# A change to a kernel

A Trainium2 kernel in raw Bass. Each change is traced through the code before it is run; then its result is given, and at the end why.

## The inputs

From the reference program:

~~~python
D_MODEL = 1024
BATCH = 1
SEQ = 512
DEPTH = 1
GRID_W = 64
HEAD_DIM = 64
A_HEADS = D_MODEL // (2 * HEAD_DIM)
A_KV_HEADS = A_HEADS // 4
A_WINDOW = 128
A_BLOCK = 128
B_HEADS = D_MODEL // (2 * HEAD_DIM)
B_KH_MAX = 8
B_KW = 16
D_FF = 4 * D_MODEL
EPS = 1e-6
A_WIDTH = A_HEADS * HEAD_DIM
A_KV_WIDTH = A_KV_HEADS * HEAD_DIM
B_WIDTH = B_HEADS * HEAD_DIM
IN_WIDTH = A_WIDTH + 2 * A_KV_WIDTH + 3 * B_WIDTH + 2 * D_MODEL
DEPTH_2 = 2
N_Q_HEADS = 8
N_KV_HEADS = 2
GQA_GROUP = N_Q_HEADS // N_KV_HEADS
ATTN_WIDTH = N_Q_HEADS * HEAD_DIM
KV_WIDTH = N_KV_HEADS * HEAD_DIM
N_CONV_GROUPS = 8
CONV_WIDTH = N_CONV_GROUPS * HEAD_DIM
MIX_WIDTH = ATTN_WIDTH + CONV_WIDTH
CONV_K = 3
WINDOW = 128
BLOCK = 128
D_FF_2 = 2816
NORM_EPS = 1e-6
Q_END = ATTN_WIDTH
K_END = Q_END + KV_WIDTH
V_END = K_END + KV_WIDTH
CB_END = V_END + CONV_WIDTH
CC_END = CB_END + CONV_WIDTH
CH_END = CC_END + CONV_WIDTH
IN_WIDTH_2 = CH_END
_drawn_inputs = setup_inputs
def setup_inputs(seed=0):
    out = dict(first_inputs(seed))
    for name, value in second_inputs(seed + 1).items():
        if name != "x":
            out[name + "_2"] = value
    return out
def setup_inputs(seed=0):
    import zlib
    import numpy as np
    out = dict(_drawn_inputs(seed))
    spreads = {}
    factors = {'norm_mix': 5.75,
     'b_gate': 21.407,
     'sink': 8.0,
     'rpb': 4.143,
     'attn_sink_2': 3.43,
     'norm_mlp': 6.297}
    for name, (base, spread) in spreads.items():
        noise = np.random.default_rng([zlib.crc32(name.encode()), seed]).standard_normal(out[name].shape)
        drawn = base * np.exp(spread * noise) if base else spread * noise
        out[name] = __import__('jax').numpy.asarray(drawn.astype(out[name].dtype))
    for name, factor in factors.items():
        out[name] = (out[name] * factor).astype(out[name].dtype)
    return out
~~~

## The kernel

This version passes the check below. Parts that the changes do not touch are left out, as marked.

~~~python
from contextlib import ExitStack
from dataclasses import dataclass
import numpy as np
from concourse import mybir
F32 = mybir.dt.float32
F32R = mybir.dt.float32r
ALU = mybir.AluOpType
ACT = mybir.ActivationFunctionType
AX_X = mybir.AxisListType.X
P = 128
TOKENS = 512
D_MODEL = 1024
HEAD = 64
HEADS = 8
KV_HEADS = 2
GROUP = HEADS // KV_HEADS
BLOCK = 128
BLOCKS = TOKENS // BLOCK
KT = D_MODEL // P
FF_CHUNK = 8
FF_RING = FF_CHUNK + 2
FF1_TILES = 4096 // P
FF2_TILES = 2816 // P
LAYERS_2 = 2
EPS = 1e-6
SCALE = HEAD ** -0.5
MASKED = 1e30
UNIT = KT * P
UNITS_HELD = 3
Z_RING = 5
WARMING = 11
GRID_W = 64
GRID_R = TOKENS // GRID_W
WIN_W = 16
BLOCK_C = BLOCK // GRID_R
SPAN_C = 2 * BLOCK_C
REL_C = 31
REL_PAD = (BLOCK_C - 1 + SPAN_C) * GRID_R
REL_ROWS = GRID_R * HEADS
FINAL = 8
HALF_BLOCK = BLOCK // 2
WINDOW_1 = [(max(0, i - 1) * BLOCK, (min(BLOCKS, i + 2) - max(0, i - 1)) * BLOCK) for i in range(BLOCKS)]
WINDOW_2 = [(max(0, i - 1) * BLOCK, (i + 1 - max(0, i - 1)) * BLOCK) for i in range(BLOCKS)]
WINDOW_B = [(0, BLOCK + HALF_BLOCK)] + [(i * BLOCK - HALF_BLOCK, 2 * BLOCK) for i in (1, 2)] + \
           [((BLOCKS - 1) * BLOCK - HALF_BLOCK, BLOCK + HALF_BLOCK)]
CHUNKS_V = [(j * BLOCK, BLOCK) for j in range(BLOCKS)]
CHUNKS_VB = [(0, HALF_BLOCK)] + [(j * BLOCK - HALF_BLOCK, BLOCK) for j in range(1, BLOCKS)] + \
            [(TOKENS - HALF_BLOCK, HALF_BLOCK)]
def whole_chunks(windows):
    return [[(s // BLOCK + c, c * BLOCK, BLOCK) for c in range(n // BLOCK)] for s, n in windows]
KEYS = {"a": WINDOW_1, "b": WINDOW_B, "c0": WINDOW_2, "c1": WINDOW_2}
CHUNKS = {"a": whole_chunks(WINDOW_1), "c0": whole_chunks(WINDOW_2), "c1": whole_chunks(WINDOW_2),
          "b": [[(i, 0, CHUNKS_VB[i][1]), (i + 1, CHUNKS_VB[i][1], CHUNKS_VB[i + 1][1])] for i in range(BLOCKS)]}
SINK = {"a": 0, "b": None, "c0": 1, "c1": 2}
BUFFERS = {"a": 1, "b": 1, "c0": 2, "c1": 2}
MIX_NORM = {"a": 0, "c0": 3, "c1": 6}
GAIN = {0: 0, 1: 1, 3: 4, 4: 5, 5: 6, 6: 7, 7: 8}
class Signal:
    def __init__(self, handle, step=1):
        self.s, self.step, self.value, self.at = handle, step, 0, {}
    def will(self, key):
        assert key not in self.at, key
        self.value += self.step
        self.at[key] = self.value
    def __getitem__(self, key):
        return self.at[key]
class Once:
    def __init__(self, engine):
        self.e, self.had = engine, {}
    def wait_ge(self, semaphore, value):
        if value > self.had.get(semaphore.name, 0):
            self.had[semaphore.name] = value
            self.e.wait_ge(semaphore, value)
# ... lines 74 to 82 left out
class Plan:
    SIGNALS = {
# ... lines 85 to 89 left out
        "norm_twice": ("norm_summed", "scaled_summed", "mean_part", "mean_mixed", "rooted", "rms_inv"),
        "norm_first": ("first_rooted", "rms_first"), "rescale": ("rescaled",),
        "stack": ("stacked_hi",), "stack_lo": ("stacked_lo",), "v_evac": (), "v_turn": ("turned", "v_copied"),
        "project": ("project_hi",), "project_lo": ("project_lo",),
        "gate": ("gated",), "merge_a": (), "merge_b": ("merged", "mg_hi", "mg_lo"), "residual": (),
        "relu": ("positive_squared", "act_hi", "act_lo"), "silu": ("silued",), "product": ("product", "act_hi", "act_lo"),
        "conv_c": (), "conv_h": ("conv_u",), "conv_own": ("conv_own",), "conv_earlier": ("conv_back_1", "conv_back_2"),
        "conv_b": ("conv_out",), "conv_hi": ("project_hi",), "conv_lo": ("project_lo",), "pad_conv": ("conv_padded",),
        "score": ("scored", "biased"), "mask_bias": ("bias_half", "bias_masked"), "softmax": ("sink_shift",),
        "exps": ("exped",), "turn": ("turned", "turn_copied"), "multiply": ("multiplied",),
        "normalise": ("row_total", "row_inv", "normalised"), "turn_out": ("turned", "y_hi"), "y_lo": ("y_lo",),
        "neg_sinks": ("neg_sinks",), "rel_bias": ("rel_spread",), "far_1": (), "far_2": (),
        "warm_root": (), "output": ("norm_summed", "rooted", "inverted"),
    }
    OF_SINKS = ("sink_shift", "row_total")
    def __init__(self, signals, units):
        self.sig, self.units, self.jobs = signals, units, []
        self.results, self.z_uses, self.banks = [], [], {}
        self.split_job, self.lo_by, self.unit_result = "split_v", {}, {}
        self.hidden, self.hidden_until = {}, []
        self.turns, self.values, self.scores, self.groups, self.chunks = [], [], [], {}, {}
        self.slot, self.beside = 0, []
        self.current, self.ready_results, self.pending_norm = 0, [], None
        self.h_last, self.x_result, self.phase_result = {}, {}, {}
    def add(self, job, key=(), r=None, z=None):
        self.jobs.append((job, key, r, z))
        for name in self.SIGNALS[job]:
            if name not in self.OF_SINKS or SINK[key[0]] is not None:
                self.sig[name].will(key)
        if r is not None and job not in ("k_step", "k_last"):
            self.sig["evacuated"].will(r)
    def value(self, name, key):
        return self.sig[name].s, self.sig[name].at[key]
    def later(self, slots, job, *key):
        self.beside.append((self.slot + slots, job, key))
        self.beside.sort(key=lambda step: step[0])
    def next_slot(self):
        while self.beside and self.beside[0][0] <= self.slot:
            self.run(*self.beside.pop(0)[1:])
        self.slot += 1
    def finish_beside(self):
        while self.beside:
            self.run(*self.beside.pop(0)[1:])
# ... lines 133 to 139 left out
        if job in ("turn", "turn_out", "v_turn"):
# ... lines 141 to 162 left out
    def z(self, name, key):
        self.z_uses.append((name, key))
        return len(self.z_uses) - 1
    def z_free(self, j):
        name, key = self.z_uses[j - Z_RING]
        return self.value(name, key)
    def split(self, u):
        self.lo_by[u] = f"w_added{u % UNITS_HELD}" if self.split_job == "split_g" else "w_lo_v"
        self.add(self.split_job, u)
        if self.split_job == "split_g":
            self.sig[self.lo_by[u]].will(u)
    def next_unit(self, r, slots=1):
        u = self.current
        self.unit_result[u] = r
        self.current += 1
        if u + UNITS_HELD < len(self.units):
            self.add("fetch", u + UNITS_HELD)
            self.later(slots, "split", u + UNITS_HELD)
    def result(self, unit, k_tiles, columns, source, bank=None):
        r = len(self.results)
        if bank is None:
            bank = (r if r < UNITS_HELD else r - 1) % 3
        self.results.append(Result(unit, k_tiles, columns, source, bank, self.banks.get(bank)))
        self.banks[bank] = r
        return r
    def steps(self, r, ks, slots=True):
        for k in ks:
            last = k == self.results[r].k_tiles - 1
            self.add("k_last" if last else "k_step", k, r)
            if last:
                self.sig["mm_done"].will(r)
            elif slots:
                self.next_slot()
    def dense(self, k_tiles, columns, source, closes_unit=True, bank=None):
        r = self.result(self.current, k_tiles, columns, source, bank)
        self.steps(r, range(k_tiles))
        if closes_unit:
            self.next_unit(r)
        self.next_slot()
        return r
    def dense_pair(self, k_tiles, source):
        pair = [self.result(self.current + n, k_tiles, 0, source) for n in range(2)]
        for r in pair:
            self.steps(r, range(k_tiles - 1))
        for r in pair:
            self.steps(r, [k_tiles - 1])
            self.next_unit(r, 0)
            self.next_slot()
        return pair
    def dense_h(self, s):
        if self.ready_results:
            return self.ready_results.pop(0)
        r = self.dense(KT, 0, ("h", s))
        self.h_last[s] = r
        if self.pending_norm is not None:
            self.norm(self.pending_norm)
            self.pending_norm = None
        return r
# ... lines 221 to 239 left out
    def norm(self, s):
        if s != 2:
            self.values.append(("rooted", s))
            self.add("norm", s, None, self.z("rms_inv", s))
            return
        self.values.append(("first_rooted", ()))
        self.turns.append(("norm_twice", s))
        self.add("norm_twice", s, None, (self.z("rooted", s), self.z("rms_inv", s)))
        self.later(12, "norm_first")
        for m in range(KT):
            self.later(16 + 4 * m, "rescale", m)
    def square(self, s, m):
        if m == 0:
            self.add("square_first", (s, m))
        else:
            self.add("square" if s > 0 else "square_zero", (s, m), None, self.z("square_sum", (s, m)))
    def norm_tile(self, s, m):
        self.add("h_tile", (s, m))
        self.square(s, m)
        if s == 2:
            if m == 0:
                self.add("scaled_first", (s, m))
            else:
                self.add("scaled", (s, m), None, self.z("scaled_sum", (s, m)))
    def output_norm_tile(self, m):
        if m < KT - 1:
            self.square(FINAL, m)
        else:
            self.add("square_last", (FINAL, m), None, self.z("norm_summed", FINAL))
        if m == KT - 2:
            self.add("warm_root")
    def stack(self, s, what):
        r = self.dense_h(s)
        self.add("stack", (s, what), r, self.z("stacked_lo", (s, what)))
        self.later(2, "stack_lo", s, what)
    def project_v(self, s, t, first):
        r = self.dense_h(s)
        starts = range(0, len(CHUNKS_V if t is None else CHUNKS_VB), 4)
        self.add("v_evac", (s, t), r, self.z("turned", (s, t, starts[-1])))
        for n, c in enumerate(starts):
            self.later(first + 2 * n, "v_turn", s, t, c)
    def project(self, s, what, t):
        r = self.dense_h(s)
        self.add("project", (what, t), r, self.z("project_lo", (what, t)))
        self.later(2, "project_lo", what, t)
    def qkv_gqa(self, s, after_v):
        self.stack(s, "k")
        self.project_v(s, None, after_v)
        for t in range(4):
            self.stack(s, t)
    def attend(self, name, first, period, delay):
        for i in range(BLOCKS):
            chunks = range(len(CHUNKS[name][i]))
            for g in range(2):
                at = first + period * (2 * i + g)
                for n in range(GROUP):
                    self.later(at + n, "score", name, i, g, n)
                for c in chunks:
                    self.later(at + delay + 2 * c, "turn", name, i, g, c)
                for c in chunks:
                    self.later(at + delay + 3 + 2 * c, "multiply", name, i, g, c)
            self.later(at + delay + 2 * len(chunks) + 5, "turn_out", name, i)
    def out_projection(self, source, s):
        for m in range(KT):
            self.residual(m, self.dense(KT, 0, source))
            self.norm_tile(s, m)
    def residual(self, m, r):
        self.add("residual", m, r)
        self.results[r].x_before = self.x_result.get(m)
        self.x_result[m] = r
# ... lines 310 to 339 left out
            for n in range(2):
                m = pair + n
                r = self.dense(4, n * P, ("y", "b"), closes_unit=n == 1)
                self.add("merge_b", m, r, self.z("mg_lo", m))
        self.out_projection(("mg",), 1)
        self.pending_norm = 1
    def second_mixer(self, layer):
        s, name = 3 + 3 * layer, f"c{layer}"
        self.phase_result[s] = len(self.results) - 1
        self.add("far_2", layer)
        self.add("pad_conv", layer)
        self.pending_norm = s
        self.qkv_gqa(s, 9)
        self.split_job = "split_g"
        self.attend(name, 5, 10, 11)
        for f in range(4):
            key = (layer, f)
            self.add("conv_c", key, self.dense_h(s))
            r = self.dense_h(s)
            self.add("conv_h", key, r, self.z("conv_u", key))
            self.later(3, "conv_own", *key)
            self.later(5, "conv_earlier", *key)
            r = self.dense_h(s)
            self.add("conv_b", key, r, self.z("project_lo", key))
            self.later(3, "conv_hi", *key)
# ... lines 365 to 389 left out
    def hidden_tile(self, s, t):
        key, place = (s, t), len(self.hidden)
        self.hidden[key] = place
        r = self.dense_h(s)
        if s == 1:
            self.add("relu", key, r, (self.z("positive_squared", key), self.z("act_lo", key)))
            return
        silu = self.z("silued", key), self.z("product", key)
        self.add("silu", key, r, silu)
        r = self.dense_h(s)
        self.add("product", key, r, (silu[1], self.z("act_lo", key)))
    def hidden_free(self, key):
        s, t = key
        place = self.hidden[key]
        return self.phase_result[s] if t < FF_RING else self.hidden_until[place - FF_RING]
# ... lines 405 to 417 left out
def half(n):
    return slice(HEAD * n, HEAD * n + HEAD)
def block(i):
    return slice(i * BLOCK, (i + 1) * BLOCK)
def by_column(ap):
    return ap.rearrange("p (r c) -> p c r", r=GRID_R)
def column_major(ap):
    return ap.rearrange("p (c r) -> p c r", r=GRID_R)
def place(name, h):
    return h if name == "b" else 2 * (h % GROUP) + h // GROUP
def value_head(name, h):
    return h if name == "b" else h // GROUP
def two_blocks(nc, dram, out):
    stack = ExitStack()
    with stack:
        def sbuf(name, shape, dt=F32, on=stack):
            return on.enter_context(nc.sbuf_tensor(name, shape, dt))
        def signal(name, step=1):
            return Signal(stack.enter_context(nc.semaphore(name)), step)
        identity = sbuf("identity", [P, P])
        ones = sbuf("ones", [P, P])
# ... lines 439 to 442 left out
        gains = sbuf("gains", [P, 10, KT])
# ... lines 444 to 461 left out
        rms_inv = sbuf("rms_inv", [P, TOKENS])
# ... lines 463 to 497 left out
            out_q2 = sbuf("out_q2", [P, TOKENS], F32, on)
            probs_2 = sbuf("probs_2", [P, 3, GROUP, 2 * BLOCK], F32, on)
            cv_hi = sbuf("cv_hi", [P, 4, TOKENS], F32R, on)
            cv_lo = sbuf("cv_lo", [P, 4, TOKENS], F32R, on)
            conv_c = sbuf("conv_c", [P, TOKENS], F32, on)
            conv_y = sbuf("conv_y", [P, TOKENS], F32, on)
            conv_u = sbuf("conv_u", [P, TOKENS + 2], F32, on)
            far_2 = sbuf("far_2", [P, HEADS, 2 * BLOCK], F32, on)
        far_1 = x[:, 0:6, :].rearrange("p a b -> p (a b)").rearrange("p (h n) -> p h n", h=HEADS)
        bank = [stack.enter_context(nc.psum_tensor(f"bank{i}", [P, TOKENS], F32)) for i in range(8)]
        dense_bank, score_bank, turn_bank, value_bank = bank[0:4], bank[3:5], bank[5:7], bank[7]
        names = dict.fromkeys(name for of in Plan.SIGNALS.values() for name in of)
        signals = {name: signal(name) for name in [*names, "mm_done", "evacuated", "ones_set", "eps_set", "rel_cleared", "spread", "rms_spread", "output_done"]}
        landed = [signal(f"w_landed{i}", 16) for i in range(UNITS_HELD)]
        first_landed = [signal(f"first_landed{q}", 16) for q in range(KT)]
        x_landed = [signal(f"x_landed{m}", 16) for m in range(KT)]
        x_back = [signal(f"x_back{m}", 16) for m in range(KT)]
        in_landed = {name: signal(f"{name}_landed", 16) for name in
                     ("gains", "identity", "far_1", "sinks", "gate_bias", "conv_w", "far_2", "rel", "bias")}
        signals["rel_kept"] = signal("rel_kept", 16)
        for i in range(UNITS_HELD):
            signals[f"w_added{i}"] = signal(f"w_added{i}", 16)
        out_stored = signal("out_stored", 16)
        units = plan_units(dram)
        plan = Plan(signals, units)
        jobs = plan.all()
        done = plan.value
# ... lines 525 to 550 left out
        def product_pairs(name, h):
            if name == "b":
                return [(qb[:, h, :], kb_hi[:, h, :]), (qb[:, h, :], kb_lo[:, h, :])]
            kv = h // GROUP
            return [(queries[name][:, h, :], keys_hi[name][:, kv, :]), (queries[name][:, h, :], keys_lo[name][:, kv, :])]
        def scores_need(name, h):
            return ("project_lo", ("qb", h // 2)) if name == "b" else ("stacked_lo", (MIX_NORM[name], h % GROUP))
        def values_need(name):
            return ("v_copied", (0, 3, 4)) if name == "b" else ("v_copied", (MIX_NORM[name], None, 0))
# ... lines 560 to 564 left out
        def turn_freed(n):
            job, key = plan.turns[n]
            if job == "norm_twice":
                return done("mean_mixed", key)
            return done({"v_turn": "v_copied", "turn": "turn_copied", "turn_out": "y_lo"}[job], key)
        def score_free(n):
            if n < 2:
                return done("evacuated", UNITS_HELD)
            return done("biased", plan.scores[n - 2])
        def stats(t, i, g):
            return t[:, i % 2, 4 * g:4 * g + 4]
        def by_place(t, name, i, g):
            first, step = place(name, 4 * g), place(name, 4 * g + 1) - place(name, 4 * g)
            return t[:, i % 2, first:first + 3 * step + 1:step]
        def x_is(s, m):
            if s == 0:
                return x_landed[m].s, 16
            return done("evacuated", x_of[s, m])
        x_of = {}
        for job, key, r, _ in jobs:
# ... lines 585 to 588 left out
        def stack_copies(s, what):
            name = name_of[s]
            q, k_hi, k_lo = queries[name], keys_hi[name], keys_lo[name]
            if what == "k":
                return ([(kv, k_hi[half(to), kv, :]) for kv in range(KV_HEADS) for to in range(2)],
                        [(kv, k_hi[half(kv), kv, :], k_lo[half(to), kv, :]) for kv in range(KV_HEADS) for to in range(2)])
            tile = [q[:, what, :], q[:, GROUP + what, :]]
            return ([(n, tile[n][half(n), :]) for n in range(2)],
                    [(n, tile[n][half(n), :], tile[n][half(1 - n), :]) for n in range(2)])
        def project_copies(key):
            what, t = key
            if what == "qb":
                return ([(n, qb[half(n), 2 * t + n, :]) for n in range(2)],
                        [(n, qb[half(n), 2 * t + n, :], qb[half(1 - n), 2 * t + n, :]) for n in range(2)])
            return ([(n, kb_hi[half(to), 2 * t + n, :]) for n in range(2) for to in range(2)],
                    [(n, kb_hi[half(n), 2 * t + n, :], kb_lo[half(to), 2 * t + n, :]) for n in range(2) for to in range(2)])
        def first_part(q):
            return slice(P * q, P * q + P)
        def gate_buffer(n):
            if n < KT:
                return (square_sum, gates_a)[n % 2][:, :]
            return gates_b[:, n % 2, :]
        def h_gain(s, m):
            return gain_product[:, m:m + 1] if s == 2 else gains[:, GAIN[s], m:m + 1]
        def tensor_program(engine):
# ... lines 614 to 617 left out
            for job, key, r, zs in jobs:
# ... lines 619 to 675 left out
                elif job == "turn_out":
                    name, i = key
                    at = turn_at[job, key]
                    pe.wait_ge(*done("normalised", key))
                    pe.wait_ge(*turn_freed(at - 2))
                    for t in range(4):
                        turn = engine.transpose(turn_bank[at % 2][:, t * P:(t + 1) * P], out_q_of[BUFFERS[name]][:, t * P:(t + 1) * P], identity[:, :])
                    turn.then_inc(signals["turned"].s, 1)
                elif job == "v_turn":
                    s, t, c0 = key
                    part = (CHUNKS_V if t is None else CHUNKS_VB)[c0:c0 + 4]
                    at = turn_at[job, key]
                    pe.wait_ge(*done("evacuated", v_result[s, t]))
                    pe.wait_ge(in_landed["identity"].s, 16)
                    if at >= 2:
                        pe.wait_ge(*turn_freed(at - 2))
                    for n, (start, rows) in enumerate(part):
                        turn = engine.transpose(turn_bank[at % 2][0:rows, n * P:(n + 1) * P], z[v_buffer[s, t] % Z_RING][:, start:start + rows], identity[:, :])
                    turn.then_inc(signals["turned"].s, 1)
                elif job in ("norm", "norm_twice"):
                    s = key
                    pe.wait_ge(signals["ones_set"].s, 1)
                    at = value_at[("rooted", s) if job == "norm" else ("first_rooted", ())]
                    if at > 0:
                        pe.wait_ge(*done(*plan.values[at - 1]))
                    pe.wait_ge(*done("square_sum", (s, KT - 1)))
                    engine.matmul(value_bank[:, :], ones[:, :], square_sum[:, :], start=True, stop=True).then_inc(signals["norm_summed"].s, 1)
                    if job == "norm_twice":
                        at = turn_at[job, s]
                        pe.wait_ge(*turn_freed(at - 2))
                        pe.wait_ge(*done("scaled_sum", (s, KT - 1)))
                        engine.matmul(turn_bank[at % 2][:, :], ones[:, :], scaled_sum[:, :], start=True, stop=True).then_inc(signals["scaled_summed"].s, 1)
                elif job == "output":
                    pe.wait_ge(*done(*plan.values[-1]))
                    pe.wait_ge(*done("square_sum", (FINAL, KT - 2)))
                    for b in range(BLOCKS):
                        engine.matmul(value_bank[:, b:b + 1], square_sum[:, block(b)], ones[:, 0:1], start=b == 0, stop=False, skip_group_check=True)
                    pe.wait_ge(*done("squared", (FINAL, KT - 1)))
                    for b in range(BLOCKS):
                        summed = engine.matmul(value_bank[:, b:b + 1], z[zs[0] % Z_RING][:, block(b)], ones[:, 0:1], start=False, stop=True, skip_group_check=True)
                    summed.then_inc(signals["norm_summed"].s, 1)
                    pe.wait_ge(*done("biased", plan.scores[-1]))
                    for b in range(BLOCKS):
                        pe.wait_ge(signals["spread"].s, b + 1)
                        engine.matmul(score_bank[0][:, block(b)], ones[:, :], z[zs[1] % Z_RING][:, block(b)],
                                      start=b == 0, stop=True, skip_group_check=True).then_inc(signals["rms_spread"].s, 1)
        v_result, v_buffer = {}, {}
        for job, key, r, zs in jobs:
            if job == "v_evac":
                v_result[key], v_buffer[key] = r, zs
        def scalar_program(engine):
            act = Once(engine)
            act.wait_ge(signals["eps_set"].s, 1)
            engine.activation(root_ready[:, :], eps_col[:, :], ACT.Copy)
            def buffer(j):
                if j >= Z_RING:
                    act.wait_ge(*plan.z_free(j))
                return z[j % Z_RING][:, :]
            def square(key, to, m, event, scale=1.0):
                act.wait_ge(*x_is(*key))
                engine.activation(to, x[:, m, :], ACT.Square, scale=scale).then_inc(event.s, 1)
            for job, key, r, zs in jobs:
                if job == "split_first":
                    act.wait_ge(first_landed[key].s, 16)
                    engine.activation(all_hi[:, :, first_part(key)], all_raw[:, :, first_part(key)], ACT.Copy).then_inc(signals["first_hi"].s, 1)
                elif job in ("split_v", "split_g"):
                    u = key
                    s, width = u % UNITS_HELD, units[u][1]
                    act.wait_ge(landed[s].s, 16 * (u // UNITS_HELD))
                    act.wait_ge(*done("mm_done", plan.unit_result[u - UNITS_HELD]))
                    engine.activation(w_hi[s][:, 0:width], w_raw[s][:, 0:width], ACT.Copy).then_inc(signals["w_hi"].s, 1)
                    if job == "split_g":
                        act.wait_ge(*done("w_hi", u))
                        engine.activation(w_lo[s][:, 0:width], w_hi[s][:, 0:width].bitcast(F32), ACT.Copy, scale=-1.0).then_inc(signals["w_minus"].s, 1)
                elif job == "h_tile":
                    s, m = key
                    act.wait_ge(*x_is(s, m))
                    act.wait_ge(in_landed["gains"].s, 16)
                    if s > 0:
                        act.wait_ge(*done("mm_done", h_until[s]))
                    if s == 2:
                        act.wait_ge(*done("gain_product", ()))
                    engine.activation(h_hi[:, m, :], x[:, m, :], ACT.Copy, scale=h_gain(s, m)).then_inc(signals["h_hi"].s, 1)
                elif job == "square_first":
                    s, m = key
                    if s > 0:
                        act.wait_ge(*done("norm_summed", s - 1))
                    square(key, square_sum[:, :], m, signals["squared"])
                elif job in ("square", "square_zero", "square_last"):
# ... lines 765 to 831 left out
                elif job == "relu":
# ... lines 833 to 838 left out
                    act.wait_ge(*done("mm_done", plan.hidden_free(key)))
                    engine.activation(act_hi[:, place_, :], squared, ACT.Copy).then_inc(signals["act_hi"].s, 1)
                elif job == "silu":
                    act.wait_ge(*done("evacuated", r))
                    act.wait_ge(*plan.z_free(zs[1]))
                    engine.activation(z[zs[1] % Z_RING][:, :], z[zs[0] % Z_RING][:, :], ACT.Silu).then_inc(signals["silued"].s, 1)
                elif job == "product":
                    act.wait_ge(*done("product", key))
                    act.wait_ge(*done("mm_done", plan.hidden_free(key)))
                    engine.activation(act_hi[:, plan.hidden[key] % FF_RING, :], z[zs[1] % Z_RING][:, :], ACT.Copy).then_inc(signals["act_hi"].s, 1)
                elif job == "exps":
                    name, i, g = key
# ... lines 851 to 863 left out
                elif job == "turn":
# ... lines 865 to 867 left out
                    if n >= 2:
                        act.wait_ge(*done("multiplied", plan.chunks[BUFFERS[name]][n - 2]))
                    engine.activation(turned_of[BUFFERS[name]][0:rows, n % 2, :], turn_bank[at % 2][0:rows, :], ACT.Copy).then_inc(signals["turn_copied"].s, 1)
                elif job == "turn_out":
                    name, i = key
                    act.wait_ge(*done("turned", key))
                    engine.activation(y_hi_of[name][:, :, block(i)], turn_bank[turn_at[job, key] % 2][:, :].rearrange("p (t n) -> p t n", t=4),
                                      ACT.Copy).then_inc(signals["y_hi"].s, 1)
                elif job == "warm_root":
                    act.wait_ge(signals["eps_set"].s, 1)
                    engine.activation(root_ready[:, :], eps_col[:, :], ACT.Sqrt)
                elif job == "output":
                    act.wait_ge(*done("norm_summed", FINAL))
                    engine.activation(token_root[:, :], value_bank[:, 0:BLOCKS], ACT.Sqrt, bias=eps_col[:, :], scale=1 / D_MODEL).then_inc(signals["rooted"].s, 1)
        h_until, conv_buffer, merge_result = {}, {}, {}
        for s in range(1, FINAL):
            h_until[s] = plan.h_last[s - 1]
        for job, key, r, zs in jobs:
            if job == "conv_b":
                conv_buffer[key] = zs
            elif job == "merge_a":
                merge_result[key] = r
            elif job == "merge_b":
                merge_result[KT + key] = r
        def stats_before(name, i):
            if i >= 2:
                return name, i - 2
            return {"a": None, "b": ("a", i + 2), "c0": ("b", i + 2), "c1": ("c0", i + 2)}[name]
        def vector_program(engine):
            v = Once(engine)
            engine.memset(ones[:, :], 1.0).then_inc(signals["ones_set"].s, 1)
            engine.memset(eps_col[:, :], EPS).then_inc(signals["eps_set"].s, 1)
            def scale_out(r, to, s, view=None):
                src, scale = dense_bank[plan.results[r].bank][:, :], rms_inv[:, :]
                if view is not None:
                    src, scale, to = view(src), view(scale), column_major(to)
                v.wait_ge(*done("rms_inv", s))
                v.wait_ge(*done("mm_done", r))
                engine.tensor_tensor(to, src, scale, ALU.mult).then_inc(signals["evacuated"].s, 1)
            def buffer(j):
                if j >= Z_RING:
                    v.wait_ge(*plan.z_free(j))
                return z[j % Z_RING][:, :]
            def rest(lo, value, hi, event):
                engine.tensor_tensor(lo, value, hi.bitcast(F32), ALU.subtract).then_inc(signals[event].s, 1)
            for job, key, r, zs in jobs:
# ... lines 914 to 985 left out
                    engine.tensor_tensor(x[:, key, :], dense_bank[plan.results[r].bank][:, :], gate_buffer(key), ALU.mult).then_inc(signals["evacuated"].s, 1)
# ... lines 987 to 1070 left out
                elif job == "normalise":
# ... lines 1072 to 1080 left out
                    if out_before(name, i):
                        v.wait_ge(*done("turned", out_before(name, i)))
                    v.wait_ge(*done("multiplied", (name, i, 1, len(CHUNKS[name][i]) - 1)))
                    heads = lambda ap: ap.rearrange("p (h d) -> p h d", d=HEAD)
                    engine.tensor_tensor(heads(to[:, :]), heads(value_bank[:, :]), inverse.unsqueeze(2).broadcast_to([P, HEADS, HEAD]),
                                         ALU.mult).then_inc(signals["normalised"].s, 1)
                elif job == "y_lo":
                    name, i = key
                    v.wait_ge(*done("y_hi", key))
                    rest(y_lo_of[name][:, :, block(i)], turn_bank[turn_at["turn_out", key] % 2][:, :].rearrange("p (t n) -> p t n", t=4),
                         y_hi_of[name][:, :, block(i)], "y_lo")
                elif job == "output":
                    v.wait_ge(*done("rooted", FINAL))
                    engine.reciprocal(token_inv[:, :], token_root[:, :]).then_inc(signals["inverted"].s, 1)
                    spread = buffer(zs[1])
                    v.wait_ge(in_landed["identity"].s, 16)
                    v.wait_ge(*done("inverted", FINAL))
                    for b in range(BLOCKS):
                        engine.tensor_scalar(spread[:, block(b)], identity[:, :], token_inv[:, b:b + 1], None, ALU.mult).then_inc(signals["spread"].s, 1)
                    v.wait_ge(signals["rms_spread"].s, BLOCKS)
                    for m in range(KT):
                        v.wait_ge(*x_is(FINAL, m))
                        engine.scalar_tensor_tensor(x[:, m, :], x[:, m, :], gains[:, 9, m:m + 1], score_bank[0][:, :],
                                                    ALU.mult, ALU.mult).then_inc(signals["output_done"].s, 1)
        stack_buffer, project_buffer, first_rescaled = {}, {}, None
        for job, key, r, zs in jobs:
            if job == "stack":
                stack_buffer[key] = zs
            elif job == "project":
                project_buffer[key] = zs
            elif job == "rescale":
                first_rescaled = max(q for q, result in enumerate(plan.results) if result.source[:2] == ("act", 1))
        def factor(r):
            return 0.5 if plan.results[r].source[0] == "act" and plan.results[r].source[1] > 1 else 1.0
        def out_before(name, i):
            if i > 0:
                return name, i - 1
            return {"a": None, "b": ("a", BLOCKS - 1), "c0": None, "c1": ("c0", BLOCKS - 1)}[name]
        def gpsimd_program(engine):
            pool = Once(engine)
            for job, key, r, zs in jobs:
                if job == "split_g":
                    s, width = key % UNITS_HELD, units[key][1]
                    pool.wait_ge(*done("w_minus", key))
                    engine.dma_start(w_lo[s][:, 0:width].bitcast(F32), w_raw[s][:, 0:width], accum_op=ALU.add).then_inc(signals[f"w_added{s}"].s, 16)
                elif job in ("square", "scaled"):
                    scaled = job == "scaled"
                    to = (scaled_sum if scaled else square_sum)[:, :]
                    name = "scaled_squared" if scaled else "squared"
                    pool.wait_ge(*done(name, key))
                    if key[1] > 1:
                        pool.wait_ge(*done("scaled_sum" if scaled else "square_sum", (key[0], key[1] - 1)))
                    engine.tensor_tensor(to, to, z[zs % Z_RING][:, :], ALU.add).then_inc(signals["scaled_sum" if scaled else "square_sum"].s, 1)
                elif job == "rel_bias":
                    rel_in, rel_out = (z[j % Z_RING] for j in zs)
                    for j in zs:
                        pool.wait_ge(*plan.z_free(j))
                    for i in range(GRID_R):
                        engine.dma_start(rel_in[i * HEADS:(i + 1) * HEADS, 0:GRID_R * REL_C].rearrange("h (a b) -> h a b", a=GRID_R),
                                         dram["rpb"][:, GRID_R - 1 - i:2 * GRID_R - 1 - i, :]).then_inc(in_landed["rel"].s, 16)
                    engine.memset(rel_out[0:REL_ROWS, 0:REL_PAD], 0.0).then_inc(signals["rel_cleared"].s, 1)
                    pad = GRID_R * GRID_R
                    pool.wait_ge(in_landed["rel"].s, 16 * GRID_R)
                    pool.wait_ge(signals["rel_cleared"].s, 1)
                    engine.tensor_scalar(rel_out[0:REL_ROWS, pad:pad + REL_C * GRID_R].rearrange("p (d r) -> p d r", r=GRID_R),
                                         rel_in[0:REL_ROWS, 0:GRID_R * REL_C].rearrange("p (r d) -> p d r", r=GRID_R),
                                         1 / SCALE, 0.0, ALU.mult, ALU.add).then_inc(signals["rel_spread"].s, 1)
                    pool.wait_ge(*done("rel_kept", ()))
                    for c in range(BLOCK_C):
                        off = (BLOCK_C - 1 - c) * GRID_R
                        engine.dma_start(rel_bias[c * GRID_R:(c + 1) * GRID_R, :, :],
                                         dram["rel_scratch"].rearrange("(r h) x -> r h x", h=HEADS)[:, :, off:off + 2 * BLOCK]).then_inc(in_landed["bias"].s, 16)
                elif job == "mask_bias":
# ... lines 1154 to 1156 left out
                    heads = lambda t, a, b: t[:, 4 * g:4 * g + 4, :].rearrange("p h (j r) -> p h j r", r=GRID_R)[:, :, a:b, :]
                    pool.wait_ge(in_landed["bias"].s, 16 * BLOCK_C)
                    if i == 0:
                        pool.wait_ge(*done("multiplied", ("a", BLOCKS - 1, 1, len(CHUNKS["a"][BLOCKS - 1]) - 1)))
                    else:
                        pool.wait_ge(*done("biased", ("b", i - 1, g, GROUP - 1)))
                    for (a, b), sign, base, event in ((lower, 1, GRID_R - 1, "bias_half"), (upper, -1, (WIN_W - 1) * GRID_R, "bias_masked")):
                        in_place = i == 1 and sign < 0
                        if sign < 0:
                            pool.wait_ge(*done("bias_half", key))
                        engine.affine_select(out=heads(masked_bias, a - first, b - first),
                                             in_=heads(masked_bias, a, b) if in_place else heads(rel_bias, a, b),
                                             compare_op=ALU.is_ge, fill=-MASKED, base=base + sign * GRID_R * a,
                                             pattern=[[0, 4], [sign * GRID_R, b - a], [0, GRID_R]], channel_multiplier=-sign).then_inc(signals[event].s, 1)
                elif job == "merge_b":
                    m = key
                    pool.wait_ge(*done("merged", m))
                    engine.dma_start(x[:, m, :], dram["x"][m * P:(m + 1) * P, :]).then_inc(x_back[m].s, 16)
                elif job == "conv_h":
                    layer, f = key
                    pool.wait_ge(*done("evacuated", r))
                    if f > 0:
                        pool.wait_ge(*done("conv_back_2", (layer, f - 1)))
                    engine.tensor_tensor(conv_u[:, 2:TOKENS + 2], z[zs % Z_RING][:, :], conv_c[:, :], ALU.mult).then_inc(signals["conv_u"].s, 1)
                elif job == "conv_b":
                    pool.wait_ge(*done("evacuated", r))
                    pool.wait_ge(*done("conv_back_2", key))
                    engine.tensor_tensor(z[zs % Z_RING][:, :], z[zs % Z_RING][:, :], conv_y[:, :], ALU.mult).then_inc(signals["conv_out"].s, 1)
        def sync_program(engine):
            sp = Once(engine)
            def fetch(u):
                s, (src, width) = u % UNITS_HELD, units[u]
                if u < 2 * UNITS_HELD:
                    sp.wait_ge(*done("first_lo", KT - 1))
                else:
                    sp.wait_ge(*done(plan.lo_by[u - UNITS_HELD], u - UNITS_HELD))
                engine.dma_start(w_raw[s][:, 0:width], src).then_inc(landed[s].s, 16)
            engine.dma_start(gains[:, :, :], dram["gains"]).then_inc(in_landed["gains"].s, 16)
            for m in range(KT):
                engine.dma_start(x[:, m, :], dram["x"][m * P:(m + 1) * P, :]).then_inc(x_landed[m].s, 16)
# ... lines 1197 to 1201 left out
            for job, key, r, zs in jobs:
                if job == "fetch":
                    fetch(key)
                elif job == "rel_bias":
                    sp.wait_ge(*done("rel_spread", ()))
                    engine.dma_start(dram["rel_scratch"], z[zs[1] % Z_RING][0:REL_ROWS, 0:REL_PAD]).then_inc(signals["rel_kept"].s, 16)
                elif job == "far_1":
                    sp.wait_ge(*done("h_lo", (0, KT - 1)))
                    sp.wait_ge(*done("squared", (0, KT - 1)))
                    engine.dma_start(far_1, dram["far_1"]).then_inc(in_landed["far_1"].s, 16)
                elif job == "far_2":
                    sp.wait_ge(*done("mm_done", plan.phase_result[3 + 3 * key]))
                    engine.dma_start(far_2[:, :, :], dram["far_2"]).then_inc(in_landed["far_2"].s, 16)
                elif job == "output":
                    for m in range(KT):
                        sp.wait_ge(signals["output_done"].s, m + 1)
                        engine.dma_start(out[m * P:(m + 1) * P, :], x[:, m, :]).then_inc(out_stored.s, 16)
            engine.wait_ge(out_stored.s, 16 * KT)
        programs = stack.enter_context(nc.Block())
        programs.tensor(tensor_program)
        programs.vector(vector_program)
        programs.scalar(scalar_program)
        programs.gpsimd(gpsimd_program)
        programs.sync(sync_program)
def plan_units(dram):
    units = []
    def column_tiles(w, tiles):
        units.extend((w[t].rearrange("p k n -> p (k n)"), w.shape[2] * w.shape[3]) for t in tiles)
    def down(w, chunk, size):
        for m in range(KT):
            src = w[m, :, chunk * FF_CHUNK:chunk * FF_CHUNK + size, :].rearrange("p k n -> p (k n)")
            units.append((src, size * P))
    def mlp(ups, w_down, n_tiles):
        n_chunks = -(-n_tiles // FF_CHUNK)
        done = 0
        for c in range(n_chunks):
            size = min(FF_CHUNK, n_tiles - c * FF_CHUNK)
            until = min(n_tiles, c * FF_CHUNK + size + 1)
            for t in range(done, until):
                for w in ups:
                    column_tiles(w, [t])
            done = until
            down(w_down, c, size)
# ... lines 1245 to 1259 left out
def tiled(w, width=P, columns=None, rows=None):
    if rows is not None:
        w = w[rows]
    if columns is not None:
        w = w[:, columns]
    k, n = w.shape
    return np.ascontiguousarray(w.reshape(k // P, P, n // width, width).transpose(2, 1, 0, 3))
def head_order():
    return np.concatenate([np.arange(HEAD) + HEAD * h for m in range(GROUP) for h in (m, m + GROUP)])
def distances():
    query = np.arange(BLOCK)[:, None]
    both = np.abs(query + BLOCK - np.arange(3 * BLOCK)[None, :])
    past = query + BLOCK - np.arange(2 * BLOCK)[None, :]
    slopes = 2.0 ** -(np.arange(HEADS) + 1.0)[None, :, None] / SCALE
    return ((-slopes * np.where(both <= BLOCK, both, MASKED)[:, None, :]).astype(np.float32),
            (-slopes * np.where((past >= 0) & (past < BLOCK), past, MASKED)[:, None, :]).astype(np.float32))
def kernel(**inputs):
# ... lines 1277 to 1295 left out
    both = lambda f, w: np.stack([f(w[layer]) for layer in range(LAYERS_2)])
    column = lambda g: g.reshape(-1, P).T
    gains = [a["norm_mix"][0], a["norm_mlp"][0], a["norm_final"]]
# ... lines 1299 to 1323 left out
    dram = {name: nc.dram_tensor(f"{name}_dram", v.shape, mybir.dt.from_np(v.dtype), kind="ExternalInput").ap()
            for name, v in arrays.items()}
    dram["rel_scratch"] = nc.dram_tensor("rel_scratch_dram", (GRID_R * HEADS, REL_PAD), F32, kind="Internal").ap()
    out = nc.dram_tensor("out_dram", (D_MODEL, TOKENS), F32, kind="ExternalOutput").ap()
# ... lines 1328 to 1331 left out
~~~

## The check

Each version is built for the chip and then run in the instruction-level simulator with its race detector on. The run must end, and the outputs must be finite and agree with the reference within bounds. A version can fail by a data race, a semaphore race, a deadlock, NaN or inf, wrong values, a read of memory that it has not written, or a refusal by the build. The simulator fills memory that was never written with NaN and refuses most reads of bytes that still belong to an earlier tile.

## Change 1, to the kernel above

~~~diff
--- before.py
+++ after.py
@@ -29,6 +29,7 @@
 UNITS_HELD = 3
 Z_RING = 5
 WARMING = 11
+BY_POOL = 2
 GRID_W = 64
 GRID_R = TOKENS // GRID_W
 WIN_W = 16
@@ -99,7 +100,7 @@
         "exps": ("exped",), "turn": ("turned", "turn_copied"), "multiply": ("multiplied",),
         "normalise": ("row_total", "row_inv", "normalised"), "turn_out": ("turned", "y_hi"), "y_lo": ("y_lo",),
         "neg_sinks": ("neg_sinks",), "rel_bias": ("rel_spread",), "far_1": (), "far_2": (),
-        "warm_root": (), "output": ("norm_summed", "rooted", "inverted"),
+        "warm_root": (), "output": ("norm_summed", "rooted", "inverted", "root_copied"),
     }
     OF_SINKS = ("sink_shift", "row_total")
     def __init__(self, signals, units):
@@ -349,7 +350,7 @@
         self.add("far_2", layer)
         self.add("pad_conv", layer)
         self.pending_norm = s
-        self.qkv_gqa(s, 9)
+        self.qkv_gqa(s, 12)
         self.split_job = "split_g"
         self.attend(name, 5, 10, 11)
         for f in range(4):
@@ -507,7 +508,7 @@
         bank = [stack.enter_context(nc.psum_tensor(f"bank{i}", [P, TOKENS], F32)) for i in range(8)]
         dense_bank, score_bank, turn_bank, value_bank = bank[0:4], bank[3:5], bank[5:7], bank[7]
         names = dict.fromkeys(name for of in Plan.SIGNALS.values() for name in of)
-        signals = {name: signal(name) for name in [*names, "mm_done", "evacuated", "ones_set", "eps_set", "rel_cleared", "spread", "rms_spread", "output_done"]}
+        signals = {name: signal(name) for name in [*names, "mm_done", "evacuated", "ones_set", "eps_set", "rel_cleared", "spread", "rms_spread", "gained", "output_done", "output_done_g"]}
         landed = [signal(f"w_landed{i}", 16) for i in range(UNITS_HELD)]
         first_landed = [signal(f"first_landed{q}", 16) for q in range(KT)]
         x_landed = [signal(f"x_landed{m}", 16) for m in range(KT)]
@@ -879,6 +880,10 @@
                 elif job == "output":
                     act.wait_ge(*done("norm_summed", FINAL))
                     engine.activation(token_root[:, :], value_bank[:, 0:BLOCKS], ACT.Sqrt, bias=eps_col[:, :], scale=1 / D_MODEL).then_inc(signals["rooted"].s, 1)
+                    for m in range(BY_POOL):
+                        engine.activation(x[:, m, :], x[:, m, :], ACT.Copy, scale=gains[:, 9, m:m + 1]).then_inc(signals["gained"].s, 1)
+                    act.wait_ge(signals["rms_spread"].s, BLOCKS)
+                    engine.activation(rms_inv[:, :], score_bank[0][:, :], ACT.Copy).then_inc(signals["root_copied"].s, 1)
         h_until, conv_buffer, merge_result = {}, {}, {}
         for s in range(1, FINAL):
             h_until[s] = plan.h_last[s - 1]
@@ -1098,7 +1103,7 @@
                     for b in range(BLOCKS):
                         engine.tensor_scalar(spread[:, block(b)], identity[:, :], token_inv[:, b:b + 1], None, ALU.mult).then_inc(signals["spread"].s, 1)
                     v.wait_ge(signals["rms_spread"].s, BLOCKS)
-                    for m in range(KT):
+                    for m in range(BY_POOL, KT):
                         v.wait_ge(*x_is(FINAL, m))
                         engine.scalar_tensor_tensor(x[:, m, :], x[:, m, :], gains[:, 9, m:m + 1], score_bank[0][:, :],
                                                     ALU.mult, ALU.mult).then_inc(signals["output_done"].s, 1)
@@ -1168,6 +1173,11 @@
                                              in_=heads(masked_bias, a, b) if in_place else heads(rel_bias, a, b),
                                              compare_op=ALU.is_ge, fill=-MASKED, base=base + sign * GRID_R * a,
                                              pattern=[[0, 4], [sign * GRID_R, b - a], [0, GRID_R]], channel_multiplier=-sign).then_inc(signals[event].s, 1)
+                elif job == "output":
+                    pool.wait_ge(*done("root_copied", FINAL))
+                    for m in range(BY_POOL):
+                        pool.wait_ge(signals["gained"].s, m + 1)
+                        engine.tensor_tensor(x[:, m, :], x[:, m, :], rms_inv[:, :], ALU.mult).then_inc(signals["output_done_g"].s, 1)
                 elif job == "merge_b":
                     m = key
                     pool.wait_ge(*done("merged", m))
@@ -1213,8 +1223,11 @@
                     sp.wait_ge(*done("mm_done", plan.phase_result[3 + 3 * key]))
                     engine.dma_start(far_2[:, :, :], dram["far_2"]).then_inc(in_landed["far_2"].s, 16)
                 elif job == "output":
-                    for m in range(KT):
-                        sp.wait_ge(signals["output_done"].s, m + 1)
+                    for m in (2, 3, 0, 4, 5, 1, 6, 7):
+                        if m < BY_POOL:
+                            sp.wait_ge(signals["output_done_g"].s, m + 1)
+                        else:
+                            sp.wait_ge(signals["output_done"].s, m - BY_POOL + 1)
                         engine.dma_start(out[m * P:(m + 1) * P, :], x[:, m, :]).then_inc(out_stored.s, 16)
             engine.wait_ge(out_stored.s, 16 * KT)
         programs = stack.enter_context(nc.Block())
~~~

### Trace

1. The diff, hunk by hunk.
- `BY_POOL = 2`: new constant.
- `SIGNALS["output"]` gains `root_copied`: one new semaphore, one `will` at the output job's key.
- `qkv_gqa(s, 9)` becomes `qkv_gqa(s, 12)`: the `v_turn` of layers c0 and c1 is scheduled three slots later; this touches `plan.turns`, `turn_bank`, the `z` ring, `turned`, `v_copied`.
- New semaphores `gained` and `output_done_g`.
- ScalarE output job: scales `x[:, 0]` and `x[:, 1]` in place, then copies `score_bank[0]` (bank 3) into `rms_inv`.
- VectorE output loop runs m = 2..7 and still reads `score_bank[0]`.
- GpSimd output job: multiplies `x[:, 0]` and `x[:, 1]` by `rms_inv`.
- Sync stores in the order 2, 3, 0, 4, 5, 1, 6, 7 with new wait values.

2. Legality and space. Three semaphores are added; the total cannot be formed, since lines 85 to 89 are left out, but the printed names and the `landed` groups come to roughly a hundred against 256 per core. The GpSimd operands `x` and `rms_inv` are both SBUF. ScalarE may read PSUM. A `Copy` with a per-partition `scale` pointer has the form of the `h_tile` line, `scale=h_gain(s, m)`, and `gains[:, 9, m:m + 1]` lies inside `[P, 10, KT]`. The key of `root_copied` is the key of `rooted`, read as `done("rooted", FINAL)`, so its value is 1.

3. The delayed `v_turn`. In `dense` with `k_tiles = 8`, `steps` calls `next_slot` seven times and `dense` once more, so one `dense_h` takes 8 slots. Take T as the slot at which `v_evac` is added. `starts = range(0, 4, 4)` gives one turn, at T+9 before and T+12 now. The query stacks end at T+8, T+16, T+24 and T+32. The `stack_lo` of the first is at T+10, so the turn now follows it and falls inside the matmuls of the second query tile.

4. Does the later turn close a cycle over the `z` ring? The buffer of `v_evac`, use j, is freed by `("turned", (s, None, 0))`. It is next taken by use j+5. The four stacks take j+1 to j+4; if the pending norm takes a use in between, the earliest j+5 is still the fourth stack, at T+32. The turn at T+12 precedes that in the job list. The turn itself waits on `evacuated` of the V result from T and on `turn_freed(at - 2)`, both earlier jobs. `attend` is called at T+32 and its first `turn` is at `at + delay` = 16 slots later, so the order of `plan.turns` is unchanged and `v_copied` precedes every `multiply`. `run` and the `v_turn` copy are left out. No cycle follows from the printed lines.

5. ScalarE's in-place scaling of `x[:, 0]` and `x[:, 1]`: who last wrote and read them? VectorE wrote them in the last residuals; ScalarE squared them after `act.wait_ge(*x_is(*key))`. The new writes come after `act.wait_ge(*done("norm_summed", FINAL))`. That increment is on a matmul behind `pe.wait_ge(*done("square_sum", (FINAL, KT - 2)))` and `squared (FINAL, KT - 1)`. The GpSimd chain for `square_sum` waits on `squared` of each m from 1 to 6; `squared` is one ScalarE counter, so the value for m = 1 also counts m = 0. The squares' reads are therefore complete, through semaphores, before the overwrite. `gains` was awaited by ScalarE in `h_tile`.

6. The write to `rms_inv`: are earlier readers done? `scale_out` on VectorE reads it while evacuating projections. The new write waits for `rms_spread >= 4`; those matmuls wait on `spread` 1 to 4, incremented by VectorE after `v.wait_ge(*done("inverted", FINAL))`. `rooted`, `norm_summed` and the final residuals lie behind that, and those residuals depend on hidden tiles made from the `scale_out` results. The VectorE output loop never touches `rms_inv`. The overwrite is ordered, and all 128 × 512 values are written before GpSimd reads them under `root_copied >= 1`.

7. GpSimd and sync counts. m = 0 waits `gained >= 1`, m = 1 waits `gained >= 2`; each ScalarE instruction adds 1. `output_done_g` reaches 1 and 2. VectorE adds six increments for m = 2..7; sync waits m − 1: 1 for m = 2, 3 for m = 4, 6 for m = 7. For m = 0 and m = 1 it waits 1 and 2 on `output_done_g`. Each semaphore has a single incrementing engine, and the Trainium skill, "PSUM — Partial Sum Buffer", gives the ScalarE, VectorE and GpSimd queues as strict FIFO. The two GpSimd instructions touch different tiles, each core on its own partitions. Eight stores give 128 = `16 * KT`. The values are x · gain · inverse root on both paths.

8. The removed trips drop `v.wait_ge(*x_is(FINAL, m))` for m = 0, 1 only; VectorE no longer touches these tiles, and m = 2 keeps its own wait.

9. Bank 3 after `rms_spread` reaches 4. `score_bank = bank[3:5]`, so `score_bank[0]` is one `[128, 512]` fp32 tensor, a whole 2 KiB bank on all four quadrants. Two readers now exist:
- ScalarE: `act.wait_ge(signals["rms_spread"].s, BLOCKS)` then `engine.activation(rms_inv[:, :], score_bank[0][:, :], ACT.Copy)`.
- VectorE: `v.wait_ge(signals["rms_spread"].s, BLOCKS)` then six `scalar_tensor_tensor(..., score_bank[0][:, :], ...)`.

10. Does anything order the two? VectorE's waits in this job are `rooted`, `z_free`, `identity`, `inverted`, `rms_spread` and `x_is(FINAL, m)`. `rooted` is incremented by the Sqrt, which comes before the copy in ScalarE's queue, so it says nothing about the copy. `x_is` waits on `evacuated`, from earlier residuals. `root_copied` is awaited by GpSimd alone. ScalarE does not wait on `output_done`. Both engines are released by the same increment, the fourth `rms_spread`, and start on the same bank and quadrants; VectorE's six instructions span the copy. The Trainium skill, "PSUM — Partial Sum Buffer", states that two engines on one bank and quadrant at once raise `PSUM_COLLISION`, that a ScalarE read against a VectorE read is included, and that colliding readers get wrong data. In the passing version VectorE was the only reader here; in `turn_out`, where both engines read one turn bank, `v.wait_ge(*done("y_hi", key))` separates them. No such line separates the new pair.

11. Weighing. Steps 2 to 8 close: the build has legal operands, the delayed turn forms no cycle, the counts match and nothing unwritten is read. Step 10 leaves one fault, present on every schedule because no semaphore links the two readers: ScalarE and VectorE read bank 3 unordered. Any wrong values would be a consequence of it. The remaining doubt is whether the race detector flags a read against a read, which the Trainium skill does not say. The forecast is a failure as a PSUM bank conflict in the output job.

Verdict before the run: it fails with a data race (chance of passing: 14 in 100).

### Result

The version failed with a data race.

~~~text
PsumBankConflict: PSUM bank conflict (core 0): DVE READ(bank3) and the earlier Activation READ(bank3) both use PSUM bank 3, partitions 0-31, and nothing orders them: the earlier instruction is Activation instruction #1240 and engine DVE is only synchronized with Activation instructions through #1237.
Prior Instruction I-19009 : ACT Activation wait:S[rms_spread]>=4 out=[dt.float32@rms_inv_set:[[512, 128], [1, 512]]] in=[dt.float32@bank3_set:[[512, 128], [1, 512]], 0, 1, 0] func=ActivationFunctionType.Copy  update:S[root_copied]++1
Current Instruction I-15968 : DVE TensorScalarPtr wait:S[evacuated]>=441 out=[dt.float32@x_set+1024:[[4096, 128], [1, 512]]] in=[dt.float32@x_set+1024:[[4096, 128], [1, 512]], dt.float32@gains_set+74:[[80, 128], [1, 1]], dt.float32@bank3_set:[[512, 128], [1, 512]]] op0=AluOpType.mult reverse0=False op1=AluOpType.mult reverse1=False apply_transpose=False is_tensor_scalar_addr=False is_scalar_tensor_tensor=True is_tensor_tensor_scan=False negate_second_output=False  update:S[output_done]++1
~~~

## Trying a fix

Step 10 found this: Activation #1240, I-19009, copies `bank3` into `rms_inv`, while VectorE's I-15968 reads `bank3` at x+1024, m = 2, ordered only through #1237. VectorE must await `root_copied` before its loop; reversing the order would instead put GpSimd's two tiles behind all six VectorE instructions.

~~~diff
--- before.py
+++ after.py
@@ -1104,4 +1104,5 @@
                         engine.tensor_scalar(spread[:, block(b)], identity[:, :], token_inv[:, b:b + 1], None, ALU.mult).then_inc(signals["spread"].s, 1)
                     v.wait_ge(signals["rms_spread"].s, BLOCKS)
+                    v.wait_ge(*done("root_copied", FINAL))
                     for m in range(BY_POOL, KT):
                         v.wait_ge(*x_is(FINAL, m))
~~~

The wait puts all six VectorE reads of bank 3 after the ScalarE copy. No cycle arises: the copy needs `rms_spread` at 4, and VectorE has issued all four `spread` increments before the new wait. `root_copied` reaches 1 once, so no count changes. The remaining risk is a fault hidden behind the first, in the in-place scaling of `x`, the reuse of `rms_inv` or the delayed `v_turn`; steps 3 to 7 found none. Chance of passing: 90 in 100.

The patched version passed the check.

The run confirms that the order of the two bank 3 readers was the fault reported; the patched version was not run on a chip. The patch cures it. It gives up the overlap of ScalarE's copy with VectorE's loop. VectorE could instead make the `rms_inv` copy itself, in its own queue; that was not tried. The `qkv_gqa(s, 12)` hunk and the GpSimd path passed only with the rest; neither is proven alone.

## Why change 1 failed

The rule comes from the Trainium skill, "PSUM — Partial Sum Buffer": two engines must not access one bank and quadrant at the same time, reads against reads included. In the original kernel the VectorE lines were safe because, once the fourth `rms_spread` increment had arrived, VectorE alone read bank 3 in this job.

A chip could be harmed too: for two engines whose reads overlap on one bank and quadrant, that skill page reports `PSUM_COLLISION` and mostly wrong data.

The trace in hindsight. Step 10 decided it, and its reading holds. The result settles the doubt in step 11: the race detector does flag a read against a read in one PSUM bank. Step 2 only estimated the semaphore total, and step 4 rested on the left-out `run` and `v_turn` copy; the patched version keeps the `qkv_gqa(s, 12)` line and the new semaphores, so those changes pass the simulator check together with the rest.

To carry over. When a change adds an access to a PSUM bank, list every other engine that touches that bank in the same phase, readers included. Two readers on different engines released by the same semaphore value are unordered unless a wait, direct or through other engines, puts one after the other has completed; without such an order they must use different banks or quadrants.
